# A change to a kernel

A Trainium2 kernel in raw Bass. Each change is traced through the code before it is run; then its result is given, and at the end why.

## The inputs

From the reference program:

~~~python
D_MODEL = 1024
BATCH = 1
SEQ = 512
DEPTH = 1
A_HEADS = 8
A_HEAD_DIM = 64
A_WIDTH = A_HEADS * A_HEAD_DIM
Q_LORA_RANK = 256
IDX_HEADS = 4
IDX_DIM = 64
TOPK_MAX = 256
Q_BLOCK = 128
B_WIDTH = 512
B_EXPAND = 128
B_HEADS = B_WIDTH // B_EXPAND
B_HEAD_V = B_WIDTH // B_HEADS
CHUNK = 16
D_FF = 4 * D_MODEL
EPS = 1e-6
COL_SIZES = (Q_LORA_RANK, A_WIDTH, A_WIDTH, IDX_DIM, IDX_HEADS,
             B_WIDTH, B_WIDTH, B_WIDTH, B_WIDTH, D_MODEL, D_MODEL)
D_IN = sum(COL_SIZES)
kernel_name = 'hybrid_dsa_hgrn2_gated_block'
_drawn_inputs = setup_inputs
def setup_inputs(seed: int = 0) -> dict:
    key = jax.random.key(seed)
    ks = jax.random.split(key, 24)
    f32 = jnp.float32
    def nrm(k, shape, fan_in):
        return jax.random.normal(k, shape, f32) * (fan_in ** -0.5)
    def gain(k, shape):
        return 1.0 + 0.05 * jax.random.normal(k, shape, f32)
    def bias(k, shape, s=0.01):
        return s * jax.random.normal(k, shape, f32)
    return {
        'x': jax.random.normal(ks[0], (BATCH, SEQ, D_MODEL), f32),
        'c': jax.random.normal(ks[1], (BATCH, D_MODEL), f32),
        'w_ada': nrm(ks[2], (DEPTH, D_MODEL, 6 * D_MODEL), D_MODEL),
        'b_ada': bias(ks[3], (DEPTH, 6 * D_MODEL), 0.02),
        'norm1_g': gain(ks[4], (DEPTH, D_MODEL)),
        'w_in': nrm(ks[5], (DEPTH, D_MODEL, D_IN), D_MODEL),
        'q_lat_norm_g': gain(ks[6], (DEPTH, Q_LORA_RANK)),
        'w_uq': nrm(ks[7], (DEPTH, Q_LORA_RANK, A_WIDTH), Q_LORA_RANK),
        'w_uq_idx': nrm(ks[8], (DEPTH, Q_LORA_RANK, IDX_HEADS * IDX_DIM), Q_LORA_RANK),
        'q_norm_g': gain(ks[9], (DEPTH, A_HEAD_DIM)),
        'k_norm_g': gain(ks[10], (DEPTH, A_HEAD_DIM)),
        'k_idx_norm_g': gain(ks[11], (DEPTH, IDX_DIM)),
        'hgrn_lb': 0.5 * jax.random.normal(ks[12], (DEPTH + 1, B_WIDTH), f32),
        'hgrn_o_norm_g': gain(ks[13], (DEPTH, B_WIDTH)),
        'w_proj_a': nrm(ks[14], (DEPTH, A_WIDTH, D_MODEL), A_WIDTH),
        'w_proj_b': nrm(ks[15], (DEPTH, B_WIDTH, D_MODEL), B_WIDTH),
        'w_out': nrm(ks[16], (DEPTH, D_MODEL, D_MODEL), D_MODEL),
        'norm2_g': gain(ks[17], (DEPTH, D_MODEL)),
        'w_mlp1': nrm(ks[18], (DEPTH, D_MODEL, D_FF), D_MODEL),
        'b_mlp1': bias(ks[19], (DEPTH, D_FF)),
        'w_mlp2': nrm(ks[20], (DEPTH, D_FF, D_MODEL), D_FF),
        'b_mlp2': bias(ks[21], (DEPTH, D_MODEL)),
    }
def setup_inputs(seed=0):
    import zlib
    import numpy as np
    out = dict(_drawn_inputs(seed))
    spreads = {}
    factors = {'norm1_g': 3.087,
     'q_lat_norm_g': 7.025,
     'q_norm_g': 8.0,
     'k_norm_g': 8.0,
     'k_idx_norm_g': 7.707,
     'hgrn_lb': 5.504,
     'hgrn_o_norm_g': 4.594,
     'b_mlp1': 25.038,
     'b_mlp2': 199.248,
     'norm2_g': 4.742}
    for name, (base, spread) in spreads.items():
        noise = np.random.default_rng([zlib.crc32(name.encode()), seed]).standard_normal(out[name].shape)
        drawn = base * np.exp(spread * noise) if base else spread * noise
        out[name] = __import__('jax').numpy.asarray(drawn.astype(out[name].dtype))
    for name, factor in factors.items():
        out[name] = (out[name] * factor).astype(out[name].dtype)
    return out
~~~

## The kernel

This version passes the check below. Parts that the changes do not touch are left out, as marked.

~~~python
from contextlib import ExitStack
import concourse.bass as bass
from concourse import mybir
F32 = mybir.dt.float32
F32R = mybir.dt.float32r
I8 = mybir.dt.int8
ALU = mybir.AluOpType
ACT = mybir.ActivationFunctionType
AXES = mybir.AxisListType
P = 128
WS = 4
EPS = 1e-6
# ... lines 13 to 16 left out
KC, TB, RC, AC, BH, IH, MH = 8, 4, 2, 4, 4, 4, 16
T, D, R, AW, HD, BW = 512, 1024, 256, 512, 64, 512
AH = AW // HD
# ... lines 20 to 22 left out
assert (KC * P, TB * P, RC * P, AC * P, BH * P, 2 * HD, TOPK) == (D, T, R, AW, BW, P, P)
# ... lines 24 to 40 left out
def hybrid_block(nc, xt, c, cols, ada_t, w_units, out):
# ... lines 42 to 53 left out
    with ExitStack() as ctx:
        base = -(-nc.sbuf_base // 32) * 32
        KB = 1024
        at = {}
        def place(name, offset, shape, dt=F32):
            at[name] = nc.alloc_sbuf_tensor_at(name, shape, dt, offset=base + offset)
            return at[name]
# ... lines 61 to 70 left out
        ob_hi = place("ob_hi", RB, [P, BH, T], F32R)
        ob_lo = place("ob_lo", RB + 8 * KB, [P, BH, T], F32R)
        u_hi = place("u_hi", RB, [P, MH, T], F32R)
        RA = 128 * KB
        kT = place("kT", RA, [P, AC, T])
        qT = place("qT", RA + 8 * KB, [P, AC, T])
        score = place("score", RA + 16 * KB, [P, TB, T])
        v_nat = place("v_nat", RA + 24 * KB, [P, TB, T])
        i_nat = place("i_nat", RA + 32 * KB, [P, TB, T])
        ada_drop = place("ada_drop", RA + 8 * KB, [P, 2, D])
        c_sig = place("c_sig", RA + 16 * KB, [P, D])
        c_row = place("c_row", RA + 24 * KB, [P, D])
        oa_hi = place("oa_hi", RA + 8 * KB, [P, AC, T], F32R)
        oa_lo = place("oa_lo", RA, [P, AC, T], F32R)
        u_lo = place("u_lo", RA, [P, MH, T], F32R)
        RL = 168 * KB
        XR = 207 * KB
        kw = place("kw", RL, [P, T])
        lat_hi = place("lat_hi", RL + 4 * KB, [P, RC, T], F32R)
        lat_lo = place("lat_lo", RL + 8 * KB, [P, RC, T], F32R)
# ... lines 91 to 96 stand in the diff
        x_sq = place("x_sq", RL + 4 * KB, [P, KC, T])
        q_sq = place("q_sq", RL + 20 * KB, [P, AC, T])
        tmp = place("tmp", RL + 28 * KB, [P, 2, T])
        rel = place("rel", RL + 28 * KB, [P, 2, T])
        rt_q = place("rt_q", RL, [P, 4, T])
        pr = place("pr", RL, [P, 2, 1280])
        prT = place("prT", XR, [P, 2, 1280])
        ada_even = place("ada_even", RA + 32 * KB, [P, D])
        ada_odd = place("ada_odd", RA + 36 * KB, [P, D])
        ada_drop2 = place("ada_drop2", RL + 10 * KB, [P, D])
        c_act = place("c_act", XR + 10 * KB, [P, D])
        hg_x = place("hg_x", RL + 16 * KB, [P, 8, T])
        hg_qk = place("hg_qk", XR, [P, 2, T])
        hg_kn = place("hg_kn", XR + 4 * KB, [P, T])
        hg_at = place("hg_at", XR + 6 * KB, [P, 2, T])
        hg_g = place("hg_g", 200 * KB + 4960, [P, T])
        q_root = place("q_root", 200 * KB + 4960 + 2 * KB, [P, TB, AH])
        q_sig = place("q_sig", RL + 8 * KB, [P, T])
        hg_t = place("hg_t", RL + 10 * KB, [P, T])
        osq = place("osq", RL + 12 * KB, [P, T])
        o_nat = place("o_nat", RL + 12 * KB, [P, T])
        hg_s = place("hg_s", RL + 14 * KB, [P, 3, P])
        sig_b = place("sig_b", RL + 16 * KB, [P, KC, T])
# ... lines 120 to 122 left out
        relu_u = place("relu_u", RL, [P, 2, T])
        sqr_u = place("sqr_u", RL + 4 * KB, [P, 2, T])
        HF = T // 2
        def tile_forms(name, homes):
            return [[(x, place(f"{name}_hi{i}_{x}", o, [P, w, HF], F32R),
                      place(f"{name}_lo{i}_{x}", o + KB * w, [P, w, HF], F32R),
                      place(f"{name}_raw{i}_{x}", o + KB * w, [P, w, HF])) for x, o, w in home]
                    for i, home in enumerate(homes)]
        whole = lambda o: [(0, o, 3)]
        tx = [tile_forms("tx", [whole(o * KB) for o in (182, 188, 194, 207, 160, 176, 213)]
                         + [[(0, 219 * KB, 1), (1, 166 * KB, 1), (2, 200 * KB, 1)]]),
              tile_forms("ty", [whole(o * KB) for o in (176, 182, 188, 194, 160, 207, 213, 64)])]
        t1_raw = place("t1_raw", RA, [P, MH, T])
        wf_home = [24 * KB, 16 * KB, 72 * KB]
        wf_hi = [place(f"wf_hi{i}", o, [P, 7, 2 * P], F32R) for i, o in enumerate(wf_home)]
        wf_home = [40 * KB, 32 * KB, 80 * KB]
        wf_lo = [place(f"wf_lo{i}", o, [P, 7, 2 * P], F32R) for i, o in enumerate(wf_home)]
        wf_raw = [place(f"wf_raw{i}", o, [P, 7, 2 * P]) for i, o in enumerate(wf_home)]
        wf_a = place("wf_a", RA + 38 * KB, [P, 2, 2 * P])
        wf_b = place("wf_b", XR + 12 * KB, [P, 2, 2 * P])
        wf_s = place("wf_s", RL + 4 * KB, [P, 4, 2 * P])
        part = place("part", RL, [P, 2, 2, HF])
        part_n = [place("part_n0", 200 * KB + 3072 + 480, [P, HF]), place("part_n1", RL + 4 * KB, [P, HF])]
# ... lines 146 to 152 stand in the diff
        sc = place("sc", RC_ + 3072 + 192, [P, 64])
        wi_nat = place("wi_nat", RC_ + 3072 + 448, [P, TB, IH])
        top8 = place("top8", RC_ + 3072 + 512, [P, 3, 8])
        smx = place("smx", RC_ + 3072 + 608, [P, 3, AH, TB])
        lvl_mask = place("lvl_mask", RC_ + 3072 + 992, [P, 7, P], I8)
        A1, LBC, OML, XRS, LRS, KRS, LEPS = (sc[:, 0:8], sc[:, 8:12], sc[:, 12:16], sc[:, 16:20], sc[:, 20:24],
                                             sc[:, 24:28], sc[:, 28:32])
        GQK = sc[:, 32:33]
        EPSC = sc[:, 33:34]
        LBD = sc[:, 34:38]
        A2 = sc[:, 40:48]
        ORS = sc[:, 56:60]
        GB2 = sc[:, 48:56]
        KIG = col[0:HD, V_KIG:V_KIG + 1]
        SHIFT1, SCALE1, GATE1, SHIFT2, SCALE2, GATE2 = (mod[:, 8 * i:8 * i + 8] for i in range(6))
        bank = [ctx.enter_context(nc.psum_tensor(f"bank{i}", [P, T], F32)) for i in range(8)]
        def sem(name):
            return ctx.enter_context(nc.semaphore(name))
        c_loaded, col_loaded = sem("c_loaded"), sem("col_loaded")
        c_spread, cs_ready, cact_ready = sem("c_spread"), sem("cs_ready"), sem("cact_ready")
        x_loaded = [sem(f"x_loaded{i}") for i in range(KC // 2)]
        ada_loaded = [sem(f"ada_loaded{i}") for i in range(NR)]
        ada_used = sem("ada_used")
        ada2_loaded, ada2_used = [sem("ada2_loaded_even"), sem("ada2_loaded_odd")], sem("ada2_used")
        w_loaded = [sem(f"w_loaded{i}") for i in range(WS)]
        hi_ready, lo_ready = sem("hi_ready"), sem("lo_ready")
        ones_ready, consts_ready, consts_step = sem("ones_ready"), sem("consts_ready"), sem("consts_step")
        dve_own, act_own = sem("dve_own"), sem("act_own")
        lb_ready, gqk_ready = sem("lb_ready"), sem("gqk_ready")
        xsq_ready, xsq_added, xsq_summed, xroot_ready, xspread = (
            sem("xsq_ready"), sem("xsq_added"), sem("xsq_summed"), sem("xroot_ready"), sem("xspread"))
        a1_ready, xn_ready, hfull_ready = sem("a1_ready"), sem("xn_ready"), sem("hfull_ready")
        slice_done, a_done = sem("slice_done"), sem("a_done")
        lat_ready, latsq_ready, latsq_added = sem("lat_ready"), sem("latsq_ready"), sem("latsq_added")
        lathi_ready = sem("lathi_ready")
        kw_ready, kwsq_ready, k_taken = sem("kw_ready"), sem("kwsq_ready"), sem("k_taken")
        ki_summed, ki_root, ki_spread, ki_ready = (sem("ki_summed"), sem("ki_root"), sem("ki_spread"),
                                                   sem("ki_ready"))
        lat_summed, lat_root = sem("lat_summed"), sem("lat_root")
# ... lines 192 to 197 stand in the diff
        t_ready, t_hi, t_lo = sem("t_ready"), sem("t_hi"), sem("t_lo")
        group_done, lin_evac = sem("group_done"), sem("lin_evac")
        wi_turned, wi_ready = sem("wi_turned"), sem("wi_ready")
        score_done, rel_ready, rel_used = sem("score_done"), sem("rel_ready"), sem("rel_used")
        i_done = sem("i_done")
        hg_sig, f_ready, k_ready, e_ready, silu_ready = (sem("hg_sig"), sem("f_ready"), sem("k_ready"),
                                                         sem("e_ready"), sem("silu_ready"))
        lvl_ready, lvl_done, lvl_taken = sem("lvl_ready"), sem("lvl_done"), sem("lvl_taken")
        ks_ready, ks_turned, kn_ready, kv_done, s_ready, o_done = (
            sem("ks_ready"), sem("ks_turned"), sem("kn_ready"), sem("kv_done"), sem("s_ready"),
            sem("o_done"))
        on_ready, o_turned = sem("on_ready"), sem("o_turned")
        osq_ready, osq_summed, ort_ready, o_ready, obhi_ready, ob_ready = (
            sem("osq_ready"), sem("osq_summed"), sem("ort_ready"), sem("o_ready"), sem("obhi_ready"),
            sem("ob_ready"))
        logit_done, logit_masked, exp_done, prob_ready = (
            sem("logit_done"), sem("logit_masked"), sem("exp_done"), sem("prob_ready"))
        prob_turned, probT_ready, pv_done, oahi_ready, oa_ready = (
            sem("prob_turned"), sem("probT_ready"), sem("pv_done"), sem("oahi_ready"), sem("oa_ready"))
# ... lines 217 to 261 left out
        RING = [2, 3]
# ... lines 263 to 286 left out
        def _(sp):
            for j in range(KC // 2):
                sp.dma_start(xT[:, 2 * j:2 * j + 2], xt_v[j]).then_inc(x_loaded[j], 16)
            def load(n, slot, width=8):
                if not isinstance(n, int) or n >= WS:
                    sp.wait_ge(lo_ready, n - WS + 1)
                src = w_units[n] if isinstance(n, int) else w_units[ds(n, 1)].rearrange("o p n -> p (o n)")
                sp.dma_start(w_raw[:, slot, 0:width], src[:, 0:width * P]).then_inc(w_loaded[slot], 16)
# ... lines 295 to 340 left out
                    load_ada(2 * KC + 2 + m)
            for first in (U_2[0], U_1[1], U_2[1]):
                with sp.Fori(0, 4) as i:
                    for j in range(4):
                        load(4 * i + (first + j), (first + j) % WS)
            for m in range(KC - 1):
                sp.wait_ge(lin_evac, E_2[1] + m + (2 if m == KC - 2 else 1))
                sp.dma_start(out_v[m], xT[:, m]).then_inc(out_written, 16)
            sp.wait_ge(lin_evac, E_2[1] + KC + 1)
            sp.dma_start(out_v[KC - 1][:, 0:T // 2], xT[:, KC - 1, 0:T // 2]).then_inc(out_written, 16)
            sp.wait_ge(out_written, 16 * KC)
        @block.gpsimd
        def _(pool):
            steps = [0]
            def step(ins):
                steps[0] += 1
                ins.then_inc(consts_step, 1)
                pool.wait_ge(consts_step, steps[0])
            step(nc.gpsimd.memset(ident[:], 0.0))
            step(nc.gpsimd.affine_select(out=ident[:], in_=ident[:], compare_op=ALU.not_equal, fill=1.0,
# ... lines 361 to 369 stand in the diff
            step(nc.gpsimd.memset(lvl_mask[:], 0.0))
            for l in range(7):
                H = 1 << l
                second = lvl_mask[:, l].rearrange("p (b two h) -> p b two h", two=2, h=H)[:, :, 1, :]
                nb = P // (2 * H)
                step(nc.gpsimd.memset(second, 1.0))
                for cm, b0, st in ((1, 0, -2 * H), (-1, H - 1, 2 * H)):
                    last = nc.gpsimd.affine_select(out=second, in_=second, compare_op=ALU.is_ge, fill=0.0,
                                                   base=b0, pattern=[[st, nb], [0, H]],
                                                   channel_multiplier=cm)
                    if l < 6 or cm > 0:
                        step(last)
            last.then_inc(consts_ready, 1)
            def split_lo(n, s):
                pool.wait_ge(hi_ready, n + 1)
                nc.gpsimd.tensor_tensor(w_lo[:, s], w_raw[:, s], w_hi[:, s].bitcast(F32),
                                        ALU.subtract).then_inc(lo_ready, 1)
            def split_range(n0, n1):
                with pool.Fori(0, (n1 - n0) // WS) as i:
                    for j in range(WS):
# ... lines 390 to 418 left out
        def _(act):
            own = [0]
            def step(ins):
                own[0] += 1
                ins.then_inc(act_own, 1)
                act.wait_ge(act_own, own[0])
# ... lines 425 to 431 left out
            def x_square(k):
                act.wait_ge(x_loaded[k // 2], 16)
                nc.scalar.activation(x_sq[:, k], xT[:, k], ACT.Square).then_inc(xsq_ready, 1)
# ... lines 435 to 475 left out
            nc.scalar.activation(kw[0:HD + IH, :], bank[2][0:HD + IH, :], ACT.Copy).then_inc(kw_ready, 1)
            act.wait_ge(t_lo, KC)
            nc.scalar.activation(kw_sq[0:HD, :], bank[2][0:HD, :], ACT.Square).then_inc(kwsq_ready, 1)
            for k in range(RC):
                act.wait_ge(lat_ready, k + 1)
                nc.scalar.activation(sq[:, k], bank[k][:], ACT.Square).then_inc(latsq_ready, 1)
            act.wait_ge(slice_done, 7)
            split_hi(U_V + 1)
            for j in range(AC):
                act.wait_ge(a_done, 4 + j)
                nc.scalar.activation(kT[:, j], bank[V_BANK + j][:], ACT.Copy).then_inc(k_taken, 1)
            act.wait_ge(ki_summed, 1)
            nc.scalar.activation(KRS, bank[2][:, 0:TB], ACT.Sqrt, scale=1.0 / HD, bias=EPSC
                                 ).then_inc(ki_root, 1)
            split_hi(U_V + 2)
            for m in range(2):
                act.wait_ge(qi_done, m + 1)
                nc.scalar.activation(qiT[:, m], bank[SCORE_BANK[m]][:], ACT.Copy).then_inc(qi_taken, 1)
            act.wait_ge(lb_ready, 1)
            act.wait_ge(lat_summed, 1)
            nc.scalar.activation(LRS, bank[1][:, 0:TB], ACT.Sqrt, scale=1.0 / R, bias=EPSC
                                 ).then_inc(lat_root, 1)
            split_hi(U_V + 3)
# ... lines 499 to 510 stand in the diff
                                     bias=EPSC).then_inc(rt_ready, 1)
            def take(g, dst):
                act.wait_ge(group_done, g + 1)
                nc.scalar.activation(q_sq[:, g], bank[Q_BANK[g]][:], ACT.Square).then_inc(qsq_ready, 1)
                nc.scalar.activation(dst, bank[Q_BANK[g]][:], ACT.Copy).then_inc(lin_evac, 1)
            nrel = [0]
            def relus(qb):
                n = (qb + 1) * P
                for h in range(IH):
                    s = nrel[0]
                    nrel[0] += 1
                    act.wait_ge(score_done, s + 1)
                    if s >= 2:
                        act.wait_ge(rel_used, s - 1)
                    nc.scalar.activation(rel[:, s % 2, 0:n], bank[SCORE_BANK[h]][:, 0:n], ACT.Relu,
                                         scale=HD ** -0.5 * IH ** -0.5).then_inc(rel_ready, 1)
            act.wait_ge(v_unit, 1)
            split_hi(U_UQ)
            relus(1)
# ... lines 530 to 539 left out
            for j in range(AC):
# ... lines 541 to 584 left out
            def o_square(h):
# ... lines 586 to 588 left out
                nc.scalar.activation(osq[:], bank[5][:], ACT.Square).then_inc(osq_ready, 1)
# ... lines 590 to 595 left out
            for j in range(2 * BH):
                take_b(j)
                if j == BH:
# ... lines 599 to 601 left out
                    square(kT[:, 0])
                    square(kT[:, 1])
                if j == 2 * BH - 2:
                    hg_keys(0)
            for h in range(BH):
# ... lines 607 to 612 left out
                else:
                    act.wait_ge(q_rooted, 1)
                    nc.scalar.activation(q_root[:], q_root[:], ACT.Sqrt).then_inc(q_rooted, 1)
                    root(7, 0, rt_q[:, 0], HD)
                    square(kT[:, 2])
                    fill_out(0)
                    root(8, 1, rt_q[:, 1], HD)
                    square(kT[:, 3])
                    root(9, 2, rt_q[:, 2], HD)
                    root(10, 3, rt_q[:, 3], HD)
# ... lines 623 to 684 left out
            for m in range(M_H):
# ... lines 686 to 688 left out
                nc.scalar.activation(sq_o[:, m % 2], xT[:, m], ACT.Square).then_inc(sqo_ready, 1)
                split_hi(U_O + m + WS)
            def half_square(m, x):
# ... lines 692 to 697 left out
                nc.scalar.activation(sq_o[:, m % 2, t], xT[:, m, t], ACT.Square).then_inc(sqo_ready, 1)
# ... lines 699 to 735 left out
            def up_square(h, j):
                w = T if j % 2 else HF
                act.wait_ge(lin_evac, E_1[h] + j + 1)
                nc.scalar.activation(u_hi[:, j, 0:w], relu_u[:, j % 2, 0:w], ACT.Square).then_inc(u_hi_ready, 1)
# ... lines 740 to 818 left out
        def _(dve):
            own = [0]
            def step(ins):
                own[0] += 1
                ins.then_inc(dve_own, 1)
                dve.wait_ge(dve_own, own[0])
            v = nc.vector
            dve.wait_ge(col_loaded, 16)
            step(v.tensor_tensor(LBD, col[:, V_LB:V_LB + BH], col[:, V_LB + BH:V_LB + 2 * BH], ALU.max))
            v.tensor_tensor(LBC, col[:, V_LB:V_LB + BH], LBD, ALU.subtract)
            v.tensor_tensor(OML, col[:, V_LB + BH:V_LB + 2 * BH], LBD, ALU.subtract).then_inc(lb_ready, 1)
# ... lines 830 to 842 left out
            step(v.tensor_tensor(x_sq[:, 5], xT[:, 5], xT[:, 5], ALU.mult))
# ... lines 844 to 854 left out
            def split_part(n, width):
                dve.wait_ge(hi_ready, n + 1)
                v.tensor_tensor(w_lo[:, n % WS, 0:width], w_raw[:, n % WS, 0:width],
                                w_hi[:, n % WS, 0:width].bitcast(F32), ALU.subtract).then_inc(lo_ready, 1)
# ... lines 859 to 868 left out
            for k in range(KC):
# ... lines 870 to 875 left out
                v.tensor_tensor(h_lo[:, k], h_full[:, k % 2], h_hi[:, k].bitcast(F32), ALU.subtract
# ... lines 877 to 881 left out
            for k in range(RC):
                dve.wait_ge(lathi_ready, k + 1)
                v.scalar_tensor_tensor(out=lat_lo[:, k], in0=bank[k][:], scalar=col[:, V_QG + k:V_QG + k + 1],
                                       in1=lat_hi[:, k].bitcast(F32), op0=ALU.mult, op1=ALU.subtract
# ... lines 886 to 888 left out
            v.tensor_tensor(lat_sq[:], sq[:, 0], sq[:, 1], ALU.add).then_inc(latsq_added, 1)
# ... lines 890 to 893 left out
            for r in (0, HD):
                v.scalar_tensor_tensor(out=kiT[r:r + HD, :], in0=kw[0:HD, :], scalar=KIG, in1=bank[2][0:HD, :],
# ... lines 896 to 898 left out
            step(v.reciprocal(LRS, LRS))
# ... lines 900 to 902 left out
            def split_lo(n):
                dve.wait_ge(hi_ready, n + 1 - (MH if n >= U_2[0] else 0))
                v.tensor_tensor(w_lo[:, n % WS], w_raw[:, n % WS], w_hi[:, n % WS].bitcast(F32),
                                ALU.subtract).then_inc(lo_ready, 1)
# ... lines 907 to 913 left out
            def lows(x, k):
# ... lines 915 to 917 left out
                v.scalar_tensor_tensor(out=h_lo[:, k, t], in0=tmp[:, s % 2, 0:T // 2], scalar=SHIFT2[:, k:k + 1],
                                       in1=h_hi[:, k, t].bitcast(F32), op0=ALU.add, op1=ALU.subtract
                                       ).then_inc(t_lo, 1)
            def head_norm(j, dst, g, rr):
                dve.wait_ge(rt_ready, j - 6)
                step(v.reciprocal(rr, rr))
# ... lines 924 to 928 left out
            for qb in range(1, TB):
# ... lines 930 to 944 left out
                step(v.tensor_tensor(diag, diag, causal[:], ALU.add))
# ... lines 946 to 963 left out
            step(v.tensor_scalar(score[:, 0, 0:P], causal[:], 0.0, FORBID, ALU.is_lt, ALU.mult))
            for l in (5, 6):
                step(v.tensor_tensor(lvl_mask[:, 4], lvl_mask[:, 4], lvl_mask[:, l], ALU.add))
            dve.wait_ge(lb_ready, 2)
            step(v.tensor_tensor(LBD, LBC, OML, ALU.add))
            step(v.reciprocal(LBD, LBD))
            v.tensor_tensor(LBC, LBC, LBD, ALU.mult)
            step(v.tensor_tensor(OML, OML, LBD, ALU.mult))
            dve.wait_ge(qsq_summed, 1)
            v.scalar_tensor_tensor(out=q_root[:], in0=bank[2][:, 0:TB * AH].rearrange("p (b h) -> p b h", b=TB),
                                   scalar=1.0 / HD, in1=LEPS.unsqueeze(2).to_broadcast([P, TB, AH]),
# ... lines 975 to 994 left out
            def o_scale(h):
                dve.wait_ge(ort_ready, h + 1)
                step(v.reciprocal(ORS, ORS))
# ... lines 998 to 1008 left out
            def head_out_lo(h):
                dve.wait_ge(obhi_ready, h + 1)
                v.tensor_tensor(ob_lo[:, h], hg_t[:], ob_hi[:, h].bitcast(F32),
                                ALU.subtract).then_inc(ob_ready, 1)
# ... lines 1013 to 1024 left out
                                               scalar=f[:, (b + 1) * P - 1:(b + 1) * P], in1=kv,
                                               op0=ALU.mult, op1=ALU.add).then_inc(s_ready, 1)
            def taken(l, h):
                dve.wait_ge(lvl_done, 8 * h + (8 if l == 4 else l + 2))
                src = bank[2 + (l + 1) % 2][:].rearrange("p (b t) -> p b t", b=TB)
                dst = hg_at[:, h % 2].rearrange("p (b t) -> p b t", b=TB)
                if l < 0:
                    if h >= 2:
                        dve.wait_ge(o_done, h - 1)
                    v.tensor_tensor(dst, src, ident[:].unsqueeze(1).to_broadcast([P, TB, P]),
                                    ALU.mult).then_inc(lvl_taken, 1)
                else:
                    dve.wait_ge(lvl_taken, 6 * h + l + 1)
                    if l == 4:
                        v.copy_predicated(dst, lvl_mask[:, l].unsqueeze(1).to_broadcast([P, TB, P]),
                                          src).then_inc(lvl_taken, 1)
                    else:
                        H = 1 << l
                        dst, src = (t.rearrange("p b (n two h) -> p b n two h", two=2, h=H)[:, :, :, 1, :]
                                    for t in (dst, src))
# ... lines 1045 to 1056 stand in the diff
                                    hg_halves("k", h, H), hg_halves("e", h, H), ALU.mult).then_inc(lvl_ready, 1)
                    ef = hg_halves("e", h, H)
                    step(v.tensor_tensor(ef, ef, hg_ends(h, H), ALU.mult))
                    if l == 0 and h:
                        states(h - 1)
                    if l == 2 and h:
                        o_sum(h - 1)
                    if l == 3 and h:
                        o_scale(h - 1)
                    if l <= 4:
                        taken(l - 1, h)
                    if l == 1 and h:
                        split_lo(U_F + 4 * h + 3)
                        if h == 2:
                            silu(3)
                    if l == 3:
                        if h == 0:
                            dve.wait_ge(lo_ready, U_F + WS)
                        split_lo(U_F + 4 * h + 4)
                        if h == 1:
# ... lines 1077 to 1088 left out
                step(v.tensor_tensor(hg("q", h), hg("q", h), hg("f", h), ALU.mult))
# ... lines 1090 to 1093 left out
                if h == 0:
                    dve.wait_ge(q_rooted, 2)
                    step(v.reciprocal(q_root[:], q_root[:]))
                    v.tensor_scalar(q_root[:], q_root[:], -(HD ** -0.5), None, ALU.mult).then_inc(q_ready, 1)
# ... lines 1098 to 1100 left out
            def ada_add(i):
                src, odd, before = ada_home(i)
# ... lines 1103 to 1106 left out
                v.tensor_tensor_reduce(out=ada_drop2[:], in0=src[:], in1=c_act[:], scale=1.0,
                                       scalar=col[:, V_BADA + f:V_BADA + f + 1], op0=ALU.mult, op1=ALU.add,
                                       accum_out=mod[:, f:f + 1]).then_inc(ada2_used, 1)
            def oa_low(j):
                dve.wait_ge(oahi_ready, j + 1)
                v.tensor_tensor(oa_lo[:, j], bank[0][:], oa_hi[:, j].bitcast(F32),
                                ALU.subtract).then_inc(oa_ready, 1)
            dve.wait_ge(q_ready, 1)
            for p in range(PAIRS + 1):
# ... lines 1116 to 1120 left out
                if p < PAIRS:
# ... lines 1122 to 1134 left out
                    for t, qb, e in heads(p):
                        s = smx[:, 2, 2 * p + e, qb:qb + 1]
                        dve.wait_ge(exp_done, 8 * p + t + 1)
                        step(v.reciprocal(s, s))
# ... lines 1139 to 1149 left out
            for m in range(KC):
# ... lines 1151 to 1163 left out
                v.tensor_tensor(ml, sa, mh.bitcast(F32), ALU.subtract).then_inc(merged_ready, 1)
# ... lines 1165 to 1226 left out
            def up_tile(h, j):
                dve.wait_ge(lin_evac, E_1[h] + j + 1)
                step(v.tensor_tensor(sqr_u[:, j % 2], relu_u[:, j % 2], relu_u[:, j % 2], ALU.mult))
                w = T if j % 2 else HF
                dve.wait_ge(u_hi_ready, MH * h + j + 1)
                v.tensor_tensor(u_lo[:, j, 0:w], sqr_u[:, j % 2, 0:w], u_hi[:, j, 0:w].bitcast(F32),
                                ALU.subtract).then_inc(t_lo, 1)
            def tforms(h, i):
# ... lines 1235 to 1238 left out
                v.tensor_tensor(t1, b11, b12, ALU.subtract).then_inc(tform_ready, 1)
                v.tensor_tensor(t3, b22, b12, ALU.subtract).then_inc(tform_ready, 1)
# ... lines 1241 to 1243 left out
                v.tensor_tensor(t4, b21, t2, ALU.subtract).then_inc(tform_ready, 1)
            def tforms_lo(h, i):
                dve.wait_ge(tform_hi, KC * h + i + 1)
                for _, hi, lo, raw in tx[h][i]:
                    v.tensor_tensor(lo[:], raw[:], hi[:].bitcast(F32), ALU.subtract)
                v.tensor_tensor(u_lo[:, 2 * i, HF:T], t1_raw[:, 2 * i, HF:T], u_hi[:, 2 * i, HF:T].bitcast(F32),
                                ALU.subtract).then_inc(pair_ready, 1)
            def sums(h, n):
                raw = raw_forms(h, n)
                first, last = form_sums(h, n, 0), form_sums(h, n, 2)
# ... lines 1254 to 1260 left out
                v.tensor_tensor(first, raw[:, W_22:W_11 + 1], raw[:, W_21:W_21 + 1].to_broadcast([P, 2, 2 * P]),
                                ALU.add).then_inc(wsum_ready, 1)
                dve.wait_ge(wsum_ready, NQ * h + n + 1)
                v.tensor_tensor(last[:, 0], first[:, 0], raw[:, W_11], ALU.add).then_inc(wform_ready, 1)
                dve.wait_ge(wform_ready, 2 * (NQ * h + n) + 1)
                v.tensor_tensor(last[:, 1], last[:, 0], raw[:, W_12], ALU.add).then_inc(wform_ready, 1)
            def forms_lo(h, n):
                hi, lo = wf_hi[n % RING[h]], wf_lo[n % RING[h]]
                dve.wait_ge(wform_hi, 2 * (NQ * h + n) + 1)
                v.tensor_tensor(lo[:, W_12:W_11 + 1], raw_forms(h, n)[:, W_12:W_11 + 1],
                                hi[:, W_12:W_11 + 1].bitcast(F32), ALU.subtract)
                dve.wait_ge(wform_hi, 2 * (NQ * h + n) + 2)
                if n == 1:
                    v.tensor_tensor(lo[:, W_S1:W_S2], wf_a[:], hi[:, W_S1:W_S2].bitcast(F32), ALU.subtract)
                    v.tensor_tensor(lo[:, W_S2:W_S4 + 1], wf_b[:], hi[:, W_S2:W_S4 + 1].bitcast(F32),
                                    ALU.subtract).then_inc(lo_ready, 1)
                else:
                    src = wf_raw[n % RING[h]][:, W_S1:W_S4 + 1] if in_place(h, n) else wf_s[:]
                    v.tensor_tensor(lo[:, W_S1:W_S4 + 1], src, hi[:, W_S1:W_S4 + 1].bitcast(F32),
                                    ALU.subtract).then_inc(lo_ready, 1)
            def parts(h, q):
                pn, d = part_n[h], 4 * h + q
                dve.wait_ge(p1_ready, d + 1)
                step(v.tensor_tensor(pn[:], part_bank(h, q, 0)[:, HF:T], part[:, 0, 0], ALU.subtract))
                dve.wait_ge(bank_done, 3 * d + 2)
                step(v.tensor_tensor(part[:, 1, 0], pn[:], part_bank(h, q, 1)[:, 0:HF], ALU.subtract))
                v.tensor_tensor(part[:, 0, 1], part_bank(h, q, 1)[:, HF:T], pn[:], ALU.subtract)
                step(v.tensor_tensor(part[:, 1, 1], part[:, 1, 0], part_bank(h, q, 1)[:, HF:T], ALU.subtract))
            def gated(m, t, src):
                return v.scalar_tensor_tensor(out=xT[:, m, t], in0=src, scalar=GATE2[:, m:m + 1], in1=xT[:, m, t],
                                              op0=ALU.mult, op1=ALU.add)
            def part_sums(h, q):
# ... lines 1293 to 1295 left out
                step(gated(2 * q, full, part[:, 0].rearrange("p o t -> p (o t)")))
# ... lines 1297 to 1300 left out
                else:
                    step(second)
# ... lines 1303 to 1306 left out
            for h in range(2):
# ... lines 1308 to 1347 left out
                first = 4 if h else 3
                sums(h, first)
                for n in range(first, NQ):
# ... lines 1351 to 1359 left out
        def _(pe):
            mm = nc.tensor.matmul
            def product(slot, b, rhs_hi, rhs_lo, js, first=True, last=True, before=None):
                n = len(js)
                for i, j in enumerate(js):
                    if before:
                        before(i)
                    f, l = first and i == 0, last and i == n - 1
# ... lines 1368 to 1373 left out
            def row_sums(b0, c0, src, kp, first, last):
                for b in range(TB):
                    for r in range(0, P, 32):
                        end = mm(bank[b0][r:r + 32, c0 + b:c0 + b + 1], src[0:kp, b * P + r:b * P + r + 32],
                                 ones[0:kp, 0:1], start=first and b == 0, stop=last and b == TB - 1)
# ... lines 1379 to 1403 left out
            def a_pass(w, k, h, units, first=False, last=False):
                for u in units:
                    end = mm(bank[u][:], w[:, k % WS, u], h[:, k], start=first, stop=last)
                return end
            pe.wait_ge(cact_ready, 2)
            for k in range(KC - 1):
                pe.wait_ge(hi_ready, k + 1)
                pe.wait_ge(t_hi, k + 1)
                a_pass(w_hi, k, h_hi, range(NA), first=k == 0)
# ... lines 1413 to 1422 left out
            for u in range(NA):
                a_pass(w_lo, k, h_hi, (u,))
                a_pass(w_hi, k, h_lo, (u,), last=True).then_inc(a_done, 1)
            pe.wait_ge(kwsq_ready, 1)
            pe.wait_ge(kw_ready, 1)
            row_sums(2, 0, kw_sq, HD, True, True).then_inc(ki_summed, 1)
            pe.wait_ge(lo_ready, U_UQI + 1)
            pe.wait_ge(lat_ready, RC)
            for m in range(2):
                b = SCORE_BANK[m]
                if b < RC:
                    pe.wait_ge(latsq_ready, b + 1)
                for i, j in enumerate((m, 2 + m)):
                    mm(bank[b][:], w_hi[:, U_UQI % WS, j], lat_hi[:, i], start=i == 0, stop=False)
                    mm(bank[b][:], w_hi[:, U_UQI % WS, j], lat_lo[:, i], start=False, stop=False)
                    end = mm(bank[b][:], w_lo[:, U_UQI % WS, j], lat_hi[:, i], start=False, stop=i == 1)
                end.then_inc(qi_done, 1)
            pe.wait_ge(ki_root, 2)
            row_spread(2, KRS).then_inc(ki_spread, 1)
            pe.wait_ge(latsq_added, 1)
            for b in range(TB):
                end = nc.tensor.transpose(bank[1][:, 8 + b * IH:8 + (b + 1) * IH],
                                          kw[HD:HD + IH, b * P:(b + 1) * P], ident[HD:HD + IH, HD:HD + IH])
# ... lines 1446 to 1462 stand in the diff
                for h in range(IH):
                    r = HD * (h % 2)
                    s = nscore[0]
                    nscore[0] += 1
                    if s >= IH:
                        pe.wait_ge(rel_ready, s - IH + 1)
                    mm(bank[SCORE_BANK[h]][:, 0:n], qiT[r:r + HD, h // 2, qb * P:(qb + 1) * P], kiT[r:r + HD, 0:n],
                       start=True, stop=True).then_inc(score_done, 1)
            def values_step(k):
                n = U_V + k // 2
                if k % 2 == 0:
                    pe.wait_ge(lo_ready, n + 1)
                if k == 0:
                    pe.wait_ge(k_taken, AC)
                j = slice(4 * (k % 2), 4 * (k % 2) + 4)
                wh, wl = (w[:, n % WS, j].rearrange("p j n -> p (j n)") for w in (w_hi, w_lo))
                for sb in range(TB):
                    t = slice(sb * P, (sb + 1) * P)
                    b = V_BANK + sb
                    mm(bank[b][:], h_hi[:, k, t], wh, start=k == 0, stop=False)
# ... lines 1483 to 1494 left out
            values_step(3)
            scores(3)
            for k in range(4, KC):
                values_step(k)
            pe.wait_ge(lo_ready, U_UQ + 1)
            pe.wait_ge(rel_ready, 3 * IH)
            for m in range(AC):
                product(U_UQ % WS, Q_BANK[m], h_rhs(lat_hi), h_rhs(lat_lo), [4 * k + m for k in range(RC)])
            def b_unit(j):
                n = U_B + j
                pe.wait_ge(lo_ready, n + 1)
                pe.wait_ge(lin_evac, G[n] - 1 if j >= 2 else j + 1)
                product(n % WS, G[n] % 2, h_rhs(h_hi), h_rhs(h_lo), range(KC))
            for j in range(2 * BH):
                b_unit(j)
                if j == 0:
                    pe.wait_ge(qsq_ready, AC)
                    pe.wait_ge(lin_evac, AC)
                if j < AC:
# ... lines 1514 to 1520 stand in the diff
            def gate_blocks(j, k0, k1):
                n = U_M + j
                b = G[n] % 2 if j < KC else j % 2 if j < KC + 2 else 1
                if k0 == 0:
                    pe.wait_ge(lo_ready, n + 1)
                    pe.wait_ge(lin_evac, G[n] - 1 if j < KC + 2 else G[n])
                for k in range(k0, k1):
                    mm(bank[b][:], w_hi[:, n % WS, k], h_hi[:, k], start=k == 0, stop=False)
                    mm(bank[b][:], w_hi[:, n % WS, k], h_lo[:, k], start=False, stop=False)
                    end = mm(bank[b][:], w_lo[:, n % WS, k], h_hi[:, k], start=False, stop=k == KC - 1)
                if k1 == KC:
                    end.then_inc(group_done, 1)
            def i_block(x):
                k, sb = divmod(x, TB)
                if k < KC - 1:
                    sb = (2, 3, 0, 1)[sb]
                n = U_F + k // 2
                if x % (2 * TB) == 0:
                    pe.wait_ge(lo_ready, n + 1)
# ... lines 1540 to 1572 left out
            def level(l, h):
# ... lines 1574 to 1580 left out
                for b in range(TB):
# ... lines 1582 to 1589 left out
                    else:
                        H = 1 << l
# ... lines 1592 to 1597 left out
            def turn_keys(h):
                pe.wait_ge(ks_ready, h + 1)
                if h == 0:
                    pe.wait_ge(rt_ready, AC)
# ... lines 1602 to 1621 left out
                    pe.wait_ge(on_ready, h)
                for b in range(TB):
                    t = slice(b * P, (b + 1) * P)
                    end = mm(bank[5][:, t], hg_at[:, h % 2, t], i_nat[:, b, h * P:(h + 1) * P], start=True,
                             stop=b == 0)
                    if b:
                        end = mm(bank[5][:, t], hg("q", h)[:, t], hg_s[:, b - 1], start=False, stop=True)
                end.then_inc(o_done, 1)
            def turn_out(h):
                pe.wait_ge(on_ready, h + 1)
                if h:
                    pe.wait_ge(o_ready, h)
                for b in range(TB):
                    t = slice(b * P, (b + 1) * P)
                    end = nc.tensor.transpose(bank[7][:, t], o_nat[:, t], ident[:])
                end.then_inc(o_turned, 1)
            pe.wait_ge(v_ready, TB)
            level(-1, 0)
            for h in range(BH):
                fill(2)
# ... lines 1642 to 1662 stand in the diff
                    turn_out(h - 1)
                level(4, h)
                fill(4)
                level(5, h)
                fill(4)
                level(6, h)
                fill(3)
                turn_keys(h)
                fill(4)
                if h < BH - 1:
                    level(-1, h + 1)
            def logits(p, t0, t1):
                for t, qb, e in heads(p)[t0:t1]:
                    i = 8 * p + t
                    r = HD * e
                    if i == 0:
                        pe.wait_ge(kn_ready, BH)
                        pe.wait_ge(lvl_taken, 6 * BH)
                        pe.wait_ge(s_ready, (TB - 1) * BH)
                        pe.wait_ge(rt_used, AC)
                    if i >= 4:
                        pe.wait_ge(logit_masked, i - 3)
                    mm(bank[LOGIT_BANK[p > 0][t % 4]][:, 0:(qb + 1) * P], qT[r:r + HD, p, qb * P:(qb + 1) * P],
                       kT[r:r + HD, p, 0:(qb + 1) * P], start=True, stop=True).then_inc(logit_done, 1)
# ... lines 1687 to 1698 left out
            def values(p):
# ... lines 1700 to 1704 left out
                for kb in range(TB):
                    w = T - kb * P
                    for e in range(2):
                        g = 2 * p + e
                        end = mm(bank[0][HD * e:HD * (e + 1), kb * P:T], v_nat[:, kb, g * HD:(g + 1) * HD],
                                 prT[:, e, OFF_K[kb]:OFF_K[kb] + w], start=kb == 0, stop=kb == TB - 1)
                end.then_inc(pv_done, 1)
            def proj_blocks(m, j0, j1, start=False, stop=False):
                n = U_P + m
                b = PROJ_BANK[m % 3] + j0 // AC
                rhs_hi, rhs_lo = (oa_hi, oa_lo) if j0 < AC else (ob_hi, ob_lo)
                for j in range(j0, j1):
                    k, w = j % AC, j == j1 - 1 and stop
# ... lines 1718 to 1778 left out
            def half_sums(x):
                pe.wait_ge(sqo_added, M_H + 1 + 2 * x)
                pe.wait_ge(sqo_ready, M_H + 3 + 3 * x)
                for i, src in enumerate((sq_acc, sq_o[:, (KC - 1) % 2])):
                    for b in (2 * x, 2 * x + 1):
                        for r in range(0, P, 32):
                            end = mm(bank[7][r:r + 32, b:b + 1], src[:, b * P + r:b * P + r + 32], ones[:, 0:1],
# ... lines 1786 to 1889 left out
def kernel(**inputs):
# ... lines 1891 to 1897 left out
    edges = np.cumsum([0, R, AW, AW, HD, IH] + [BW] * 4 + [D, D])
# ... lines 1899 to 1903 left out
    units[0:KC, :, R:R + HD + IH] = blocks(kw)
# ... lines 1905 to 1923 left out
    for first, name in ((V_G1, "norm1_g"), (V_G2, "norm2_g"), (V_QG, "q_lat_norm_g"), (V_B1, "b_mlp1"),
                        (V_B2, "b_mlp2"), (V_BADA, "b_ada"), (V_LB, "hgrn_lb"), (V_OG, "hgrn_o_norm_g")):
        w = a[name].reshape(-1, P).T
        cols[:, first:first + w.shape[1]] = w
    for first, name in ((V_HQ, "q_norm_g"), (V_HK, "k_norm_g"), (V_KIG, "k_idx_norm_g")):
        cols[:, first] = np.tile(a[name].reshape(-1), 2)
# ... lines 1930 to 1937 left out
~~~

## The check

Each version is built for the chip and then run in the instruction-level simulator with its race detector on. The run must end, and the outputs must be finite and agree with the reference within bounds. A version can fail by a data race, a semaphore race, a deadlock, NaN or inf, wrong values, a read of memory that it has not written, or a refusal by the build. The simulator fills memory that was never written with NaN and refuses most reads of bytes that still belong to an earlier tile. The race detector takes semaphore waits and drains, with what follows from them, as order. Queue order serves between TensorE's matmuls and transposes, except in the row-tile case below; on another engine it does not order a compute instruction's write after an earlier compute instruction's read, whatever the distance. It also counts as data races, when nothing orders them, two engines on one PSUM bank and 32-partition quadrant, reads included; two matmuls from different row tiles of one tiling mode into one bank and quadrant; and two Pool instructions in which different Q7 cores both read or both write the same 16 partitions, the cores being counted from each operand's start partition. A wait on an engine's compute instruction covers its earlier compute instructions. Most reads of SBUF or PSUM bytes last written under another tensor's name are refused, padding included.

## Change 1, to the kernel above

~~~diff
--- before.py
+++ after.py
@@ -91,6 +91,8 @@
         kiT = place("kiT", RL + 12 * KB, [P, T])
         qiT = place("qiT", RL + 16 * KB, [P, RC, T])
         sq = place("sq", RL + 20 * KB, [P, 2, T])
+        sq_lo = place("sq_lo", RL + 20 * KB, [P, 2, T], F32R)
+        sq_hi = place("sq_hi", RL + 10 * KB, [P, 2, T], F32R)
         h_full = place("h_full", RL + 24 * KB, [P, 2, T])
         kw_sq = place("kw_sq", RL + 24 * KB, [P, T])
         lat_sq = place("lat_sq", RL + 26 * KB, [P, T])
@@ -146,7 +148,7 @@
         RC_ = 200 * KB
         ident = place("ident", RC_, [P, P])
         ones = place("ones", RC_ + 512, [P, P])
-        twins = place("twins", RC_ + 1024, [P, P])
+        twins = place("twins", RC_ + 1024, [P, P], F32R)
         causal = place("causal", RC_ + 1536, [P, P])
         col = place("col", RC_ + 2048, [P, N_COL])
         mod = place("mod", RC_ + 3072, [P, 6 * KC])
@@ -192,6 +194,7 @@
         qi_done, qi_taken, v_unit, v_ready = sem("qi_done"), sem("qi_taken"), sem("v_unit"), sem("v_ready")
         qsq_ready, qsq_summed, q_rooted, q_ready = (sem("qsq_ready"), sem("qsq_summed"), sem("q_rooted"),
                                                     sem("q_ready"))
+        sqhi_ready, sqlo_ready = sem("sqhi_ready"), sem("sqlo_ready")
         sq_ready, sq_summed, rt_ready, rt_used = (sem("sq_ready"), sem("sq_summed"), sem("rt_ready"),
                                                   sem("rt_used"))
         mod_ready = sem("mod_ready")
@@ -361,9 +364,9 @@
                                          base=0, pattern=[[-1, P]], channel_multiplier=1))
             step(nc.gpsimd.memset(ones[:], 1.0))
             nc.gpsimd.memset(EPSC, EPS).then_inc(ones_ready, 1)
-            step(nc.gpsimd.memset(twins[:], 0.0))
-            step(nc.gpsimd.memset(twins[0:HD, 0:HD], 1.0))
-            step(nc.gpsimd.memset(twins[HD:P, HD:P], 1.0))
+            step(nc.gpsimd.memset(twins[:].bitcast(F32), 0.0))
+            step(nc.gpsimd.memset(twins[0:HD, 0:HD].bitcast(F32), 1.0))
+            step(nc.gpsimd.memset(twins[HD:P, HD:P].bitcast(F32), 1.0))
             step(nc.gpsimd.memset(causal[:], 0.0))
             step(nc.gpsimd.affine_select(out=causal[:], in_=causal[:], compare_op=ALU.is_ge, fill=MASKED,
                                          base=0, pattern=[[-1, P]], channel_multiplier=1))
@@ -499,12 +502,13 @@
             nc.scalar.activation(LBC, LBC, ACT.Exp)
             nc.scalar.activation(OML, OML, ACT.Exp).then_inc(lb_ready, 1)
             nsq = [0]
-            def square(src, buf=sq):
+            def square(src):
                 s = nsq[0]
                 nsq[0] += 1
                 if s >= 2:
                     act.wait_ge(sq_summed, s - 1)
-                nc.scalar.activation(buf[:, s % 2], src, ACT.Square).then_inc(sq_ready, 1)
+                nc.scalar.activation(sq_hi[:, s % 2], src, ACT.Square).then_inc(sqhi_ready, 1)
+                nc.scalar.activation(sq[:, s % 2], src, ACT.Square).then_inc(sq_ready, 1)
             def root(j, s_last, dst, width):
                 act.wait_ge(sq_summed, s_last + 1)
                 nc.scalar.activation(dst, bank[6 + j % 2][:], ACT.Sqrt, scale=1.0 / width,
@@ -1045,12 +1049,18 @@
                         m = lvl_mask[:, l].rearrange("p (n two h) -> p n two h", two=2, h=H)[:, :, 1, :]
                         v.copy_predicated(dst, m.unsqueeze(1).to_broadcast([P, TB, P // (2 * H), H]),
                                           src).then_inc(lvl_taken, 1)
+            def squares_lo(s):
+                dve.wait_ge(sq_ready, s + 1)
+                v.tensor_tensor(sq_lo[:, s % 2], sq[:, s % 2], sq_hi[:, s % 2].bitcast(F32), ALU.subtract
+                                ).then_inc(sqlo_ready, 1)
             hg_prep(0)
             for h in range(BH):
                 dve.wait_ge(k_ready, h + 1)
                 dve.wait_ge(e_ready, h + 1)
                 for l in range(7):
                     H = 1 << l
+                    if h == 0 and l < AC:
+                        squares_lo(l)
                     if l >= 2 or h:
                         dve.wait_ge(lvl_done, 8 * h + l - 2 * (l == 1))
                     v.tensor_tensor(hg_qk[:, l % 2].rearrange("p (b two h) -> p b two h", two=2, h=H),
@@ -1446,17 +1456,13 @@
             end.then_inc(wi_turned, 1)
             row_sums(1, 0, lat_sq, P, True, True).then_inc(lat_summed, 1)
             ns = [0]
-            def sum_square(j, first, last, ones_, buf=sq):
-                s = ns[0]
-                ns[0] += 1
-                pe.wait_ge(sq_ready, s + 1)
-                if first and j >= 9:
+            def sum_squares(j, s):
+                pe.wait_ge(sqlo_ready, s + 1)
+                if j >= 9:
                     pe.wait_ge(rt_ready, j - 8)
-                mm(bank[6 + j % 2][:], ones_[:], buf[:, s % 2], start=first, stop=last
-                   ).then_inc(sq_summed, 1)
-            def sum_squares(j, n, ones_):
-                for i in range(n):
-                    sum_square(j, i == 0, i == n - 1, ones_)
+                b = bank[6 + j % 2]
+                mm(b[:], twins[:], sq_hi[:, s % 2], start=True, stop=False)
+                mm(b[:], twins[:], sq_lo[:, s % 2], start=False, stop=True).then_inc(sq_summed, 1)
             nscore = [0]
             def scores(qb):
                 n = (qb + 1) * P
@@ -1514,7 +1520,7 @@
                     for b in range(TB):
                         for r in range(0, P, 32):
                             end = mm(bank[2][r:r + 32, AH * b + 2 * j:AH * b + 2 * j + 2],
-                                     q_sq[:, j, b * P + r:b * P + r + 32], twins[:, 0:P:HD],
+                                     q_sq[:, j, b * P + r:b * P + r + 32], twins[:, 0:P:HD].bitcast(F32),
                                      start=j == 0 and b == 0, stop=j == AC - 1 and b == TB - 1)
                 if j == AC - 1:
                     end.then_inc(qsq_summed, 1)
@@ -1642,21 +1648,21 @@
                 if h:
                     keys_values(h - 1)
                 else:
-                    sum_squares(7, 1, twins)
+                    sum_squares(7, 0)
                 level(0, h)
                 fill(3)
                 if h:
                     outputs(h - 1)
                 else:
-                    sum_squares(8, 1, twins)
+                    sum_squares(8, 1)
                 level(1, h)
                 fill(4)
                 if h == 0:
-                    sum_squares(9, 1, twins)
+                    sum_squares(9, 2)
                 level(2, h)
                 fill(4)
                 if h == 0:
-                    sum_squares(10, 1, twins)
+                    sum_squares(10, 3)
                 level(3, h)
                 fill(4)
                 if h:
~~~

### Trace

1. The hunks, in order.
   - Placement: `sq_lo` (F32R, RL+20..24 KB, the bytes of `sq`) and `sq_hi` (F32R, RL+10..14 KB).
   - `twins` becomes F32R at the same place and size.
   - Semaphores `sqhi_ready` and `sqlo_ready` are new.
   - The three Pool memsets of `twins` write through `.bitcast(F32)`.
   - ACT `square` writes `sq_hi` and then `sq`.
   - DVE gains `squares_lo(s)`, called for h = 0, l = 0..3.
   - PE `sum_squares(j, s)` does two F32R matmuls into bank 6+j%2 and waits on `sqlo_ready`.
   - The q_sq sums read `twins[:, 0:P:HD].bitcast(F32)`.
   - The four call sites pass s = 0..3.

2. Operand types on PE. `mm(b[:], twins[:], sq_hi[:, s % 2], start=True, stop=False)` pairs F32R with F32R, and so does the `sq_lo` matmul. The stationary operand is 128 columns and the output is 512 fp32 columns, one 2 KiB bank, which the Trainium skill gives as the limit. The q_sq matmul pairs F32 `q_sq` with `twins` viewed as F32. The view keeps the element size, so the step of 64 stays. No pair mixes types.

3. Does `twins` hold legal F32R data? The memsets write 0.0 and 1.0, which survive any shortened mantissa. The write is under the name `twins`, so the name rule is met. Elsewhere every printed F32R matmul operand is written by an instruction with F32R output, and raw data has its own F32 name, as in `tile_forms`. A builder check that demands a rounding producer would object here. The Trainium skill does not say that one exists, so this stays a residual risk of refusal.

4. The value. `sq_hi` is the rounded square, and `sq_lo = sq - sq_hi` is the remainder written as F32R. Times 1.0 and summed over 64 partitions in fp32 PSUM, hi plus lo recovers nearly the full square. `start=True` then `start=False` into one bank forms one accumulation group, with no other group opened between them on PE. ACT Square with F32R output is already used for `u_hi`. The values hold.

5. Order inside one square, s = 0. ACT writes `sq_hi[:, 0]`, then `sq[:, 0]` with `sq_ready` 1. DVE waits `sq_ready >= s + 1`; a wait on an ACT compute instruction covers its earlier compute instructions, so `sq_hi` is covered as well, and no wait on `sqhi_ready` is needed. DVE writes `sq_lo[:, 0]` over `sq[:, 0]`, element onto the same element in one instruction. PE waits `sqlo_ready >= 1`, which covers both operands. `sq_lo` is last written under its own name.

6. Reuse of a slot, s = 2. ACT waits `sq_summed >= 1`. That increment sits on the second matmul, after the `sq_hi` read in PE order, and PE had waited on DVE's read of `sq`. The ACT overwrites of `sq_hi[:, 0]` and `sq[:, 0]` are ordered after all readers. For s = 3 the wait is `sq_summed >= 2`, with the same chain on slot 1.

7. What lived at RL+10..14 KB before? The second chunk of `lat_lo` (RL+10..12) and `kiT` (RL+12..14). PE reads `lat_lo` last in the U_UQ products and `kiT` last in `scores(3)`, which precedes them. `square(kT[:, 0])` stands at `if j == BH:` after `take_b(j)`. ACT's `take` already waits `group_done` of the Q groups, and b units come later in PE order. DVE's writes of both buffers precede those PE reads through ready semaphores. `ada_drop` and `x_sq` users are older still. The old data is closed.

8. What comes to RL+10..14 KB next? `hg_t` (RL+10), `osq` and `o_nat` (RL+12), and later `ada_drop2`. The printed use of `hg_t` is `head_out_lo`, for a finished head; `outputs(h - 1)` starts with h = 1. PE's last `sq_hi` read, `sum_squares(10, 3)`, is issued in h = 0 before `outputs(0)`, whose `o_done` gates the output chain. Does `hg_prep` or `silu` also use `hg_t` in head 0? Those bodies are left out. Neighbours do not reach in: `rt_q` ends at RL+8, `pr` and `q_sig` at RL+10, and `hg_s` starts at RL+14.

9. `sq` lies inside `hg_x` (RL+16..32), as it did before. The new writer is DVE, before the same PE reads. ACT's later work follows `root(10, 3, ...)`, which still waits `sq_summed` 4, so the last read of `sq_lo` is still covered on ACT. `q_sq` shares RL+20..28; its sums precede b unit 4 on PE, and `take_b(4)` precedes the first square.

10. Deadlock, l = 0: DVE waits `sq_ready` 1, which ACT gave at j = 4, before `hg_keys(0)`. PE's `sum_squares(7, 0)` waits `sqlo_ready` 1; DVE reaches it after `hg_prep(0)`, `k_ready` and `e_ready`, none needing that sum on the printed lines.
    l = 1: DVE first passes `taken(-1, 0)`, which needs `lvl_done` 1 from `level(-1, 0)`, already issued. `sq_ready` 2 is early. PE then gets `sqlo_ready` 2.
    l = 2: `taken(0, 0)` needs `lvl_done` 2 from `level(0, 0)`, which PE issues before needing `sqlo_ready` 3. `sq_ready` 3 needs `root(7, 0)` with `sq_summed` 1, from the first sum.
    l = 3: `taken(1, 0)` needs `lvl_done` 3 from `level(1, 0)`. `sq_ready` 4 needs `fill_out(0)`, `root(8, 1)` and `sq_summed` 2.

11. Could `fill_out(0)` need DVE past l = 3? In the former code PE itself stopped for `sq_ready` 4 ahead of `level(3)`, after 2 + 3 + 4 + 4 = 13 fill steps. PE's part of those is unchanged; `level(2, 0)` needs DVE only through its l = 2 multiply. DVE's `split_lo(U_F + 4)` at l = 3 serves a unit that `i_block` reaches only at x = 32, beyond 13. No cycle appears, though the body of `fill_out` is left out.

12. Bank reuse: j = 9 waits `rt_ready` 1 (root 7 has read bank 7) and j = 10 waits `rt_ready` 2 (root 8, bank 6). The old `first` condition was always true with n = 1, so no wait is lost. The dropped PE wait on `sq_ready` is replaced by the DVE chain.

13. Pool: the memsets keep their steps, so `consts_step` and `consts_ready` counts stand. Two more semaphores are added; the total cannot be formed because NR is left out.

14. Weighing: no race, cycle, stale read or numerical loss follows from the printed lines. The riskiest new access is the write of `sq_hi` over `kiT` and `lat_lo`, closed by `act.wait_ge(group_done, g + 1)` in `take`. A refusal over the bitcast memsets of `twins`, or a hidden early use of `hg_t`, remains possible. The forecast is that the version passes.

Verdict before the run: it passes the check (chance of passing: 66 in 100).

### Result

The version passed the check.

## Why change 1 passed

A near version failed with a data race:

~~~text
RaceCondition: Single-core race (core 0)
WRITE(sq_hi_79) without proper synchronization with prior op WRITE(hg_x_94) which is Pool instruction #53, but this WRITE is only synchronized with Pool instructions through #48.
Prior Instruction I-723 :  PL Memset out=[dt.float32@hg_x_94_set+3072:[[4096, 128], [1, 512]]] mode=Const constant=1065353216  update:S[e_ready]++1
Current Instruction I-984 : ACT Activation wait:S[qsq_summed]>=1 out=[dt.float32r@sq_hi_79_set:[[1024, 128], [1, 512]]] in=[dt.float32@kT_61_set:[[2048, 128], [1, 512]], 0, 1, 0] func=ActivationFunctionType.Square  update:S[sqhi_ready]++1
~~~

From that version to this one:

~~~diff
--- before.py
+++ after.py
@@ -93,5 +93,5 @@
         sq = place("sq", RL + 20 * KB, [P, 2, T])
         sq_lo = place("sq_lo", RL + 20 * KB, [P, 2, T], F32R)
-        sq_hi = place("sq_hi", RL + 28 * KB, [P, 2, T], F32R)
+        sq_hi = place("sq_hi", RL + 10 * KB, [P, 2, T], F32R)
         h_full = place("h_full", RL + 24 * KB, [P, 2, T])
         kw_sq = place("kw_sq", RL + 24 * KB, [P, T])
~~~

The place where this could most easily have broken is the home of `sq_hi`, since `square` makes ACT write it in a region that several buffers share. In the near version `sq_hi` stood at `RL + 28 * KB`. There slot 0 is the same 2 KiB as `hg_x[:, 6]`: `hg_x` starts at `RL + 16 * KB`, and element offset 3072 is 6 × 512. Pool instruction #53 fills those bytes with the constant 1065353216 (1.0) and raises `e_ready`. ACT's Square carries only `qsq_summed>=1`, and the message says ACT is synchronized with Pool through #48. The rule comes from the message: two engines' writes to the same bytes need proper synchronization between them.

The line `sq_hi = place("sq_hi", RL + 10 * KB, [P, 2, T], F32R)` takes the buffer out of `hg_x`. At RL+10..14 KB the last printed tenants before it are the second chunk of `lat_lo` and `kiT`. Their last printed PE reads are the U_UQ products and `scores(3)`, both issued before `end.then_inc(qsq_summed, 1)`. A wait on a PE compute instruction covers its earlier compute instructions, so the wait printed on the near version's Square orders the new write after those reads; the one-line diff leaves that wait in place in the passing version.

Every PE read then waits for `sqlo_ready`, which follows both ACT writes.

On a chip. No chip run of this version is shown, and a pass in the simulator leaves that open.

The trace in hindsight. The forecast was right. Steps 7 and 8 decided it by checking the tenants of RL+10..14 KB. Step 7 closed the old ones with `take`'s `group_done`; the message shows `qsq_summed>=1` on the near version's Square, a later PE point that covers both last reads.

Step 7 is false in "`ada_drop` and `x_sq` users are older still": `ada_drop` is at RA+8..16 KB (136..144 KB), while `sq_hi` is at 178..182 KB; `x_sq` does overlap.

Step 11 is false in "`i_block` reaches only at x = 32": `h_hi` has KC = 8 slices, so k ends at 7 and x at 31, unit U_F+3.

Steps 8 and 11 rested on left-out bodies (`hg_prep`, `silu`, `fill_out`, `level`). The pass settles, for the simulator, the doubts over the bitcast memsets, early `hg_t` use and a cycle.

To carry over. When a change gives a scratch buffer an address inside a shared region, list every name that overlaps those bytes, constant fills by Pool included, and find for each the wait that orders its last access against the new write.
